# A change to a kernel

A Trainium2 kernel in Tile. Each change is traced through the code before it is run; then its result is given, and at the end why.

## The reference

~~~python
import jax, jax.numpy as jnp
from jax import lax
import numpy as np
D_MODEL = 1024
BATCH = 1
SEQ = 256
DEPTH = 2
CHUNK = 64
D_MIX = D_MODEL
POOL_WINDOWS = (2, 4, 8, 16)
N_POOL_GROUPS = len(POOL_WINDOWS)
D_POOL = D_MIX // 4
POOL_GC = D_POOL // N_POOL_GROUPS
D_SGU = D_MIX // 2
SGU_HEADS = 4
SGU_HD = D_SGU // SGU_HEADS
SGU_BLOCK = 128
D_CONV = D_MIX - D_POOL - D_SGU
CONV_W = 3
D_IN = D_POOL + 2 * D_SGU + 3 * D_CONV
SPLITS = (D_POOL, D_POOL + D_SGU, D_POOL + 2 * D_SGU, D_POOL + 2 * D_SGU + D_CONV, D_POOL + 2 * D_SGU + 2 * D_CONV)
D_FF = (7 * D_MODEL) // 2
N_EXPERTS = 8
TOP_K = 2
N_DENSE = (DEPTH + 1) // 2
N_MOE = DEPTH // 2
EPS = 1e-6
kernel_name = "hybrid_pool_sgu_shortconv_moe"
def rmsnorm(x, g):
    xf = x.astype(jnp.float32)
    y = xf * lax.rsqrt(jnp.mean(xf * xf, axis=-1, keepdims=True) + EPS)
    return (y * g.astype(jnp.float32)).astype(x.dtype)
def layernorm(x, g, b):
    xf = x.astype(jnp.float32)
    mu = jnp.mean(xf, axis=-1, keepdims=True)
    var = jnp.mean(jnp.square(xf - mu), axis=-1, keepdims=True)
    y = (xf - mu) * lax.rsqrt(var + EPS)
    return (y * g.astype(jnp.float32) + b.astype(jnp.float32)).astype(x.dtype)
def swiglu(h, w_gate, w_up, w_down):
    return (jax.nn.silu(h @ w_gate) * (h @ w_up)) @ w_down
def pool_mixer(a, pool_w, pool_scale):
    bsz, seq, _ = a.shape
    af = a.astype(jnp.float32).reshape(bsz, seq, N_POOL_GROUPS, POOL_GC)
    cs = jnp.cumsum(af, axis=1)
    pos = jnp.arange(seq)
    outs = []
    for g, w in enumerate(POOL_WINDOWS):
        c = cs[:, :, g]
        c_prev = jnp.pad(c, ((0, 0), (w, 0), (0, 0)))[:, :seq]
        count = jnp.minimum(pos + 1, w).astype(jnp.float32)[None, :, None]
        outs.append((c - c_prev) / count - af[:, :, g])
    d = jnp.stack(outs, axis=2).astype(a.dtype)
    y = jnp.einsum("bsgc,gcd->bsgd", d, pool_w)
    return y.reshape(bsz, seq, D_POOL) * pool_scale
def sgu_mixer(u, v, ln_g, ln_b, w_s, b_s):
    bsz, seq, _ = u.shape
    n_blk = seq // SGU_BLOCK
    vn = layernorm(v, ln_g, ln_b).reshape(bsz, n_blk, SGU_BLOCK, SGU_HEADS, SGU_HD)
    cid = jnp.arange(SGU_BLOCK) // CHUNK
    mask = (cid[:, None] >= cid[None, :]).astype(w_s.dtype)
    mixed = jnp.einsum("hij,bnjhc->bnihc", w_s * mask, vn) + b_s.T[None, None, :, :, None]
    return u * mixed.reshape(bsz, seq, D_SGU)
def short_conv_mixer(gb, gc, xc, conv_w):
    z = gc * xc
    zc = lax.conv_general_dilated(
        z, conv_w[:, None, :], window_strides=(1,), padding=[(CONV_W - 1, 0)],
        dimension_numbers=("NWC", "WIO", "NWC"), feature_group_count=D_CONV)
    return gb * zc
def token_mixer(h, w_in, pool_w, pool_scale, sgu_ln_g, sgu_ln_b, sgu_w, sgu_b, conv_w, group_g, w_out):
    p = h @ w_in
    a, u, v, gb, gc, xc = jnp.split(p, list(SPLITS), axis=-1)
    y_a = pool_mixer(a, pool_w, pool_scale)
    y_b = sgu_mixer(u, v, sgu_ln_g, sgu_ln_b, sgu_w, sgu_b)
    y_c = short_conv_mixer(gb, gc, xc, conv_w)
    y = jnp.concatenate([
        rmsnorm(y_a, group_g[:D_POOL]),
        rmsnorm(y_b, group_g[D_POOL:D_POOL + D_SGU]),
        rmsnorm(y_c, group_g[D_POOL + D_SGU:]),
    ], axis=-1)
    return y @ w_out
def moe_ffn(h, router_w, router_b, w_gate, w_up, w_down):
    bsz, seq, d = h.shape
    t = h.reshape(bsz * seq, d)
    logits = t.astype(jnp.float32) @ router_w.astype(jnp.float32) + router_b.astype(jnp.float32)
    top_v, top_i = lax.top_k(logits, TOP_K)
    gates = jax.nn.softmax(top_v, axis=-1)
    combine = jnp.sum(jax.nn.one_hot(top_i, N_EXPERTS, dtype=jnp.float32) * gates[..., None], axis=1)
    out = jnp.zeros((bsz * seq, d), jnp.float32)
    for e in range(N_EXPERTS):
        y_e = swiglu(t, w_gate[e], w_up[e], w_down[e])
        out = out + combine[:, e:e + 1] * y_e.astype(jnp.float32)
    return out.astype(h.dtype).reshape(bsz, seq, d)
def setup_inputs(seed: int = 0) -> dict:
    key = jax.random.key(seed)
    ks = jax.random.split(key, 24)
    def nrm(k, shape, scale):
        return jax.random.normal(k, shape, jnp.float32) * scale
    return {
        "x": nrm(ks[0], (BATCH, SEQ, D_MODEL), 1.0),
        "norm1_g": 1.0 + nrm(ks[1], (DEPTH, D_MODEL), 0.05),
        "w_in": nrm(ks[2], (DEPTH, D_MODEL, D_IN), D_MODEL ** -0.5),
        "pool_w": nrm(ks[3], (DEPTH, N_POOL_GROUPS, POOL_GC, POOL_GC), POOL_GC ** -0.5),
        "pool_scale": 1.0 + nrm(ks[4], (DEPTH, D_POOL), 0.1),
        "sgu_ln_g": 1.0 + nrm(ks[5], (DEPTH, D_SGU), 0.05),
        "sgu_ln_b": nrm(ks[6], (DEPTH, D_SGU), 0.02),
        "sgu_w": nrm(ks[7], (DEPTH, SGU_HEADS, SGU_BLOCK, SGU_BLOCK), SGU_BLOCK ** -0.5),
        "sgu_b": 1.0 + nrm(ks[8], (DEPTH, SGU_HEADS, SGU_BLOCK), 0.05),
        "conv_w": nrm(ks[9], (DEPTH, CONV_W, D_CONV), CONV_W ** -0.5),
        "group_g": 1.0 + nrm(ks[10], (DEPTH, D_MIX), 0.05),
        "w_out": nrm(ks[11], (DEPTH, D_MIX, D_MODEL), D_MIX ** -0.5),
        "norm2_g": 1.0 + nrm(ks[12], (DEPTH, D_MODEL), 0.05),
        "ffn_w_gate": nrm(ks[13], (N_DENSE, D_MODEL, D_FF), D_MODEL ** -0.5),
        "ffn_w_up": nrm(ks[14], (N_DENSE, D_MODEL, D_FF), D_MODEL ** -0.5),
        "ffn_w_down": nrm(ks[15], (N_DENSE, D_FF, D_MODEL), D_FF ** -0.5),
        "router_w": nrm(ks[16], (N_MOE, D_MODEL, N_EXPERTS), D_MODEL ** -0.5),
        "router_b": nrm(ks[17], (N_MOE, N_EXPERTS), 0.01),
        "moe_w_gate": nrm(ks[18], (N_MOE, N_EXPERTS, D_MODEL, D_FF), D_MODEL ** -0.5),
        "moe_w_up": nrm(ks[19], (N_MOE, N_EXPERTS, D_MODEL, D_FF), D_MODEL ** -0.5),
        "moe_w_down": nrm(ks[20], (N_MOE, N_EXPERTS, D_FF, D_MODEL), D_FF ** -0.5),
        "final_g": 1.0 + nrm(ks[21], (D_MODEL,), 0.05),
    }
def reference(x, norm1_g, w_in, pool_w, pool_scale, sgu_ln_g, sgu_ln_b, sgu_w, sgu_b, conv_w,
              group_g, w_out, norm2_g, ffn_w_gate, ffn_w_up, ffn_w_down, router_w, router_b,
              moe_w_gate, moe_w_up, moe_w_down, final_g):
    for l in range(DEPTH):
        h = rmsnorm(x, norm1_g[l])
        x = x + token_mixer(h, w_in[l], pool_w[l], pool_scale[l], sgu_ln_g[l], sgu_ln_b[l],
                            sgu_w[l], sgu_b[l], conv_w[l], group_g[l], w_out[l])
        h = rmsnorm(x, norm2_g[l])
        j = l // 2
        if l % 2 == 0:
            x = x + swiglu(h, ffn_w_gate[j], ffn_w_up[j], ffn_w_down[j])
        else:
            x = x + moe_ffn(h, router_w[j], router_b[j], moe_w_gate[j], moe_w_up[j], moe_w_down[j])
    return rmsnorm(x, final_g)
_drawn_inputs = setup_inputs
def setup_inputs(seed=0):
    import zlib
    import numpy as np
    out = dict(_drawn_inputs(seed))
    spreads = {}
    factors = {'sgu_ln_b': 3.386, 'router_b': 4.577}
    for name, (base, spread) in spreads.items():
        noise = np.random.default_rng([zlib.crc32(name.encode()), seed]).standard_normal(out[name].shape)
        drawn = base * np.exp(spread * noise) if base else spread * noise
        out[name] = __import__('jax').numpy.asarray(drawn.astype(out[name].dtype))
    for name, factor in factors.items():
        out[name] = (out[name] * factor).astype(out[name].dtype)
    return out
~~~

## The kernel

This version passes the check below. Parts that the changes do not touch are left out, as marked.

~~~python
from contextlib import ExitStack
import concourse.bass as bass
import concourse.tile as tile
from concourse import mybir
from concourse._compat import with_exitstack
F32 = mybir.dt.float32
F32R = mybir.dt.float32r
BF16 = mybir.dt.bfloat16
I32 = mybir.dt.int32
AF = mybir.ActivationFunctionType
ALU = mybir.AluOpType
AX = mybir.AxisListType
PSUM = bass.MemoryType.PSUM
P = 128
D = 1024
T = 256
NB = T // P
KD = D // P
FF = 3584
NPAN = FF // 512
NE = 8
EPS = 1e-6
PAD = 16
OFF = 1000.0
NEG = -3.0e38
C_PS, C_CW, C_GA, C_GC, C_SB, C_RW = 0, 4, 16, 20, 24, 32
# ... lines 27 to 33 stand in the diff
                 w_in, w_out, w_gate, w_up, w_down, m_gate, m_up, m_down, out):
    nc = tc.nc
    NRAW, NWC, NWH = 7, 5, 8
    cst = ctx.enter_context(tc.tile_pool(name="cst", bufs=1))
    wp = ctx.enter_context(tc.tile_pool(name="wp", bufs=2))
    sb = ctx.enter_context(tc.tile_pool(name="sb", bufs=2))
    mxs = ExitStack()
    mx = mxs.enter_context(tc.tile_pool(name="mx", bufs=1))
    ps = ctx.enter_context(tc.tile_pool(name="ps", bufs=4, space=PSUM))
    def bank(tag, name):
        return ps.tile([P, 512], F32, tag=tag, name=name)
# ... lines 45 to 48 left out
    def panel_steps(n_exp):
        steps = []
        if n_exp == 1:
            flat = [(0, n) for n in range(NPAN)]
        else:
            flat = [(2 * p + j, n) for p in range(n_exp // 2) for n in range(NPAN) for j in range(2)]
# ... lines 55 to 65 left out
    def add_ffn(steps, g, u, d):
        for kind, e, n in steps:
            src = {"G": g, "U": u, "D": d}[kind]
# ... lines 69 to 73 left out
    moe0 = 2 * len(order)
    add_ffn(moe_steps, m_gate, m_up, m_down)
    NW = len(order)
    extra = []
    HALF = (0, 2 * NW - 1)
    raws, conv, pos, slots = {}, {}, [0, 0, 0], {}
# ... lines 80 to 87 left out
    def w_dma(j, between=None):
        while pos[0] < min(j, NW):
            i = pos[0]
            tag, bufs = raw_tag(i)
# ... lines 92 to 105 left out
    def w_conv(j, eng=None):
        while pos[1] < min(j, 2 * NW):
            i = pos[1]
            w_dma(i // 2 + 1)
            r = raws[i // 2][:, (i % 2) * 1024:(i % 2 + 1) * 1024]
            h = wp.tile([P, 1024], F32R, tag="wh", name=f"wh{i}", bufs=NWH)
            lo = wp.tile([P, 1024], F32R, tag="wl", name=f"wl{i}", bufs=NWC)
            for q in [slice(0, 512), slice(512, 1024)] if i in HALF else [slice(0, 1024)]:
                nc.scalar.copy(h[:, q], r[:, q])
            e = eng or nc.vector
            cut = 704 if i >= 2 * NW - 4 else 1024
            e.tensor_tensor(lo[:, :cut], r[:, :cut], h[:, :cut].bitcast(F32), op=ALU.subtract)
            if cut < 1024:
                nc.gpsimd.tensor_tensor(lo[:, cut:], r[:, cut:], h[:, cut:].bitcast(F32), op=ALU.subtract)
            conv[i] = (h, lo)
            pos[1] += 1
            if i % 2:
                del raws[i // 2], r
    def piece(k, hold=False):
        i = pos[2]
        pos[2] += 1
        w_dma(NW)
# ... lines 128 to 134 stand in the diff
        first = pos[2]
        w_conv(first + NWC)
        return [piece(k, True) for _ in range(n)]
    def release(chain, n=NWC):
        with ExitStack() as st:
            for ins in chain:
                st.enter_context(tc.issue_after(ins.ins))
            w_conv(min(pos[2] + NWC, pos[1] + n))
    def mm3(o, xh, xl, wh, wl, start, stop):
        nc.tensor.matmul(o, xh, wh, start=start, stop=False)
        nc.tensor.matmul(o, xl, wh, start=False, stop=False)
        nc.tensor.matmul(o, xh, wl, start=False, stop=stop)
    xs = cst.tile([P, NB, D], F32, name="xs")
    con = cst.tile([P, N_CON], F32, name="con")
    par = cst.tile([P, C_WS], F32, name="par")
# ... lines 150 to 152 left out
    nc.scalar.dma_start(con[:, :P], consts[:, :P])
    nc.scalar.dma_start(par, params[:, :C_WS])
    w_dma(1, lambda: nc.sync.dma_start(xs[:, 0, 512:], x[:P, 512:]))
    nc.sync.dma_start(xs[:, 1], x[P:])
# ... lines 157 to 159 left out
    nc.sync.dma_start(con[:, P:], consts[:, P:K_RC])
    nc.sync.dma_start(rcnt, consts[:, K_RC:].rearrange("p (c t) -> p c t", c=2))
    def load_rows(l, eng):
        lnr = mx.tile([P, D], F32, tag="lnr", name=f"lnr{l}")
        eng.dma_start(lnr, rows[l].partition_broadcast(P))
        gbr = mx.tile([P, 512], F32, tag="gbr", name=f"gbr{l}")
        eng.dma_start(gbr, rows_s[l].partition_broadcast(P))
        return lnr, gbr
# ... lines 168 to 174 stand in the diff
    mhalf = cst.tile([P, 2], F32, name="mhalf")
    nc.vector.memset(mhalf, -0.5)
    nc.scalar.copy(mhalf[:, 1:2], mhalf[:, 0:1])
    ones_b = cst.tile([P, P], BF16, name="ones_b")
    nc.vector.memset(ones_b, 1.0)
    tri_b = cst.tile([P, P], BF16, name="tri_b")
    rwg = cst.tile([P, KD, NE], F32, name="rwg")
    def load_rest():
        nc.vector.tensor_copy(tri_b, con[:, K_TRI:K_TRI + P])
        nc.gpsimd.memset(wsT[64:, :, :, :64], 0.0)
        nc.vector.tensor_tensor(scg, par[:, C_PS:C_PS + 4], par[:, C_GA:C_GA + 4], op=ALU.mult)
        nc.vector.tensor_tensor(rwg, par[:, C_RW:C_RW + 64].rearrange("p (k e) -> p k e", k=KD),
                                par[:, C_N2 + 8:C_N2 + 16].unsqueeze(2).to_broadcast([P, KD, NE]), op=ALU.mult)
# ... lines 188 to 193 left out
    rb_t = cst.tile([P, NE], F32, name="rb_t")
    nc.gpsimd.dma_start(rb_t, rb.partition_broadcast(P))
    scg = cst.tile([P, 4], F32, name="scg")
    apad = mx.tile([P, 2, PAD + T], F32, name="apad")
    nc.gpsimd.memset(apad[:, :, :PAD], 0.0)
    s_t = mx.tile([P, 2, PAD + T], F32, name="s_t")
    nc.gpsimd.memset(s_t[:, :, :PAD], 0.0)
    t_t = mx.tile([P, 2, PAD + T], F32, name="t_t")
    nc.gpsimd.memset(t_t[:, :, :PAD], 0.0)
# ... lines 203 to 209 stand in the diff
        return (r, i) if ins else r
    last_junk = []
    def stats(b, nm, ins=False):
        junk = t2(f"junk{nm}{b}", BF16)
        last_junk[:] = [junk]
        ss = [col(f"ss{nm}{b}{i}") for i in range(2)]
        for i in range(2):
            q = slice(i * 512, (i + 1) * 512)
            nc.scalar.activation(junk, xs[:, b, q], AF.Square, scale=1.0 / 32.0, accum_out=ss[i])
        tot = col(f"tot{nm}{b}")
        nc.vector.scalar_tensor_tensor(tot, ss[0], EPS, ss[1], op0=ALU.add, op1=ALU.add)
        if ins:
            return (tot, *rstd_of(tot, f"rs{nm}{b}", True))
        return tot, rstd_of(tot, f"rs{nm}{b}")
    def transpose4(src, i, nm, tag="mm"):
# ... lines 225 to 231 left out
    def big(name, dt=F32R):
        return sb.tile([P, KD, T], dt, tag="big", name=name, bufs=4)
# ... lines 234 to 245 left out
    def token_products(acc, hT, lT, groups, between=None):
        k0 = 0
        for gi, n in enumerate(groups):
            ws = group(2, n) if n > 1 else [piece(2)]
            for b in range(NB):
                tk = slice(b * P, (b + 1) * P)
                for j in range(2 * n):
                    kk = k0 + j
                    wh, wl = ws[j // 2]
# ... lines 255 to 258 left out
    def channel_products(acc, hT, lT):
        for c in range(2):
            wh, wl = piece(8)
# ... lines 262 to 277 left out
    def mixer(l, hT, lT, tots, rss, after):
        def token_panel(nm, tag):
            acc = [bank(tag, f"{nm}{l}{b}") for b in range(NB)]
            token_products(acc, hT, lT, (3, 1) if nm == "v" else (1, 1, 1, 1))
            return acc
        def channel_panel(nm, tag="mm"):
# ... lines 284 to 307 left out
        us = []
# ... lines 309 to 369 left out
        py = bank("dn", f"py{l}").rearrange("p (c t) -> p c t", c=2)
# ... lines 371 to 400 left out
        def project(acc, b, k, w, first, last):
            wh, wl = w
# ... lines 403 to 425 left out
        if l == 1:
            mxs.close()
            extra[:] = [ctx.enter_context(tc.tile_pool(name="wx", bufs=1)), pos[0]]
# ... lines 429 to 444 left out
    def dense_ffn(hT, lT, rss, after):
        gact, hTs, acc = {}, {}, {}
# ... lines 447 to 449 left out
        for kind, e, n in dense_steps:
            last = n == NPAN - 1
            if kind == "G" and n == 0:
                pp = [bank("mm", f"G0{b}") for b in range(NB)]
                token_products(pp, hT, lT, (3, 1))
                gs = []
                for b in range(NB):
                    gt = t2(f"sg0{b}")
# ... lines 458 to 460 left out
            elif kind == "G":
                for i in range(2):
                    pp = channel_products(bank("mm", f"G{n}{i}"), hT, lT)
                    gt = t2(f"sg{n}{i}")
# ... lines 465 to 467 left out
            elif kind == "U":
                for i in range(2):
                    pp = channel_products(bank("mm", f"U{n}{i}"), hT, lT)
                    if n == 0:
# ... lines 472 to 476 left out
                        gt = t2(f"sgT{i}")
                        nc.vector.tensor_tensor(v(gt), v(pt), rB, op=ALU.mult)
                    else:
                        gt = gact.pop((n, i))
                        nc.gpsimd.tensor_tensor(v(gt), v(gt), rB, op=ALU.mult)
                    nc.vector.tensor_tensor(gt, gt, pp, op=ALU.mult)
                    hh, hl = t2(f"hh{n}{i}", F32R), t2(f"hl{n}{i}", F32R)
                    split(hh, hl, gt)
                    hTs[n, i] = (v(hh), v(hl))
            else:
# ... lines 487 to 491 left out
                for g in (1, 3) if last else (1, 1, 1, 1):
                    ws = group(1, g) if g > 1 else [piece(1)]
                    for b in range(NB):
                        tk = slice(b * P, (b + 1) * P)
                        for j, (wh, wl) in enumerate(ws):
                            hh, hl = hTs[n, (k0 + j) // 2]
                            c = (k0 + j) % 2
                            for i in range(2):
                                q = slice(i * 512, (i + 1) * 512)
                                mm3(acc[b, i], hh[:, c, tk], hl[:, c, tk], wh[:, 0, q], wl[:, 0, q],
                                    n == 0 and k0 + j == 0, last and k0 + j == 3)
                        if last and k0 > 0:
                            with tc.high_priority():
                                for i in range(2):
                                    q = slice(i * 512, (i + 1) * 512)
                                    nc.vector.tensor_tensor(xs[:, b, q], acc[b, i], xs[:, b, q], op=ALU.add)
                            release(after(b))
                    k0 += g
    posm = cst.tile([P, NB, NE, 2], F32, name="posm")
# ... lines 511 to 517 stand in the diff
    rank = cst.tile([P, NB, NE], F32, name="rank")
    selb = cst.tile([P, NB, NE], BF16, name="selb")
    rsx = cst.tile([P, NB, 2], F32R, name="rsx")
    last_pow = []
    def route_block(b, xh, xl):
        pts = [transpose4(xs[:, b], i, f"r{b}{i}") for i in range(2)]
        xT = []
        for i in range(2):
            t = t2(f"rT{b}{i}")
            if i == 0:
                nc.scalar.copy(t, pts[i])
            else:
                nc.vector.tensor_copy(t, pts[i])
            xT.append(t.rearrange("p (c t) -> p c t", c=4))
        _, rs, pw = stats(b, "r", True)
# ... lines 533 to 542 left out
        gt = sb.tile([P, NE, NE], F32, tag="r64", name=f"r_gt{b}", bufs=2)
        eq = sb.tile([P, NE, NE], F32, tag="r64", name=f"r_eq{b}", bufs=2)
        nc.vector.tensor_tensor(gt, li, lj, op=ALU.is_gt)
        nc.vector.tensor_tensor(eq, li, lj, op=ALU.is_equal)
        nc.vector.tensor_tensor(eq, eq, tri8, op=ALU.mult)
        nc.vector.tensor_tensor(gt, gt, eq, op=ALU.add)
# ... lines 549 to 559 left out
        for _ in range(n):
            nc.tensor.matmul(pw, ones_b, last_junk[0], start=True, stop=True)
    def route_slots():
        pr = bank("mm", "prank")
# ... lines 564 to 574 left out
    def route_rest(pr):
        def s8(name):
            return cst.tile([P, NB, NE], F32, name=name)
        def s1(name):
            return cst.tile([P, NB, 1], F32, name=name)
        tmp, hot = s8("r_tmp"), [s8("r_o0"), s8("r_o1")]
        mx = [s1("r_m0"), s1("r_m1")]
        for r in range(2):
            nc.vector.tensor_scalar(hot[r], rank, float(r), None, op0=ALU.is_equal)
            nc.vector.tensor_tensor(tmp, hot[r], lg, op=ALU.mult)
            nc.vector.tensor_reduce(mx[r], tmp, axis=AX.X, op=ALU.add)
        ex, den, p1, p2 = s1("r_ex"), s1("r_den"), s1("r_p1"), s1("r_p2")
        nc.vector.tensor_tensor(ex, mx[1], mx[0], op=ALU.subtract)
        nc.scalar.activation(ex, ex, AF.Exp)
        nc.vector.tensor_scalar(den, ex, 1.0, None, op0=ALU.add)
        nc.vector.reciprocal(p1, den)
        nc.vector.tensor_tensor(p2, ex, p1, op=ALU.mult)
        comb = s8("r_comb")
        nc.vector.tensor_tensor(comb, hot[0], p1.to_broadcast([P, NB, NE]), op=ALU.mult)
        nc.vector.tensor_tensor(tmp, hot[1], p2.to_broadcast([P, NB, NE]), op=ALU.mult)
        nc.vector.tensor_tensor(comb, comb, tmp, op=ALU.add)
        nc.vector.tensor_copy(combx[:, :, :, 0], comb)
        nc.vector.tensor_tensor(combx[:, :, :, 1], comb, combx[:, :, :, 0].bitcast(F32), op=ALU.subtract)
        cm = cst.tile([P, 1], F32, name="r_cm")
        nc.vector.tensor_reduce(cm, pr[:, 16:24], axis=AX.X, op=ALU.max)
        nc.vector.tensor_copy(cmax, cm)
    def one_hot(p, nm):
        S = sb.tile([P, NB, 2, P], F32R, tag="S", name=f"S{nm}{p}", bufs=1)
# ... lines 603 to 608 left out
    def one_hot_T(S, e, nm):
        return slot_rest(slot_products(S, e, nm), e, nm)
    def slot_products(S, e, nm):
        j = e % 2
        pst = bank("mm", f"pst{nm}")
        for b in range(NB):
            nc.tensor.transpose(pst[:, b * P:(b + 1) * P], S[:, b, j].bitcast(F32), ident)
        for b in range(NB):
            nc.tensor.matmul(pst[:, T:T + 2], S[:, b, j], rsx[:, b], start=b == 0, stop=b == 1)
        for b in range(NB):
            nc.tensor.matmul(pst[:, T + 2:T + 4], S[:, b, j], combx[:, b, e], start=b == 0, stop=b == 1)
        return pst
    def slot_rest(pst, e, nm):
        ST = sb.tile([P, NB, P], F32R, tag="ST", name=f"ST{nm}", bufs=4)
        nc.scalar.copy(ST, pst[:, :T].rearrange("p (b t) -> p b t", b=NB))
        pv = pst[:, T:T + 4].rearrange("p (s h) -> p s h", h=2)
        rh = sb.tile([P, 2], F32, tag="rh", name=f"rh{nm}", bufs=2)
# ... lines 626 to 636 stand in the diff
        gather_low(px, i, X)
    def gather_products(S, xh, xl, i, nm, tag):
        px = bank(tag, f"px{nm}{i}").rearrange("p (c j t) -> p c j t", c=2, j=2)
        for c in range(2):
            q = slice((i * 2 + c) * P, (i * 2 + c + 1) * P)
            for b in range(NB):
                r = S[:, b].rearrange("p j t -> p (j t)")
                o = px[:, c].rearrange("p j t -> p (j t)")
                nc.tensor.matmul(o, xh[:, b, q], r, start=b == 0, stop=False)
                nc.tensor.matmul(o, xl[:, b, q], r, start=False, stop=b == 1)
        return px
# ... lines 648 to 670 stand in the diff
        nc.vector.scalar_tensor_tensor(yl, acc, rs[:, 1:2], yh.bitcast(F32), op0=ALU.mult, op1=ALU.subtract)
        return yh, yl
    def scatter(ys, i, nm):
        q = slice(i * 512, (i + 1) * 512)
        for b in range(NB):
            po = bank("mm", f"po{nm}{b}{i}")
            for m, (ST, y) in enumerate(ys):
                nc.tensor.matmul(po, ST[:, b], y[0], start=m == 0, stop=False)
                nc.tensor.matmul(po, ST[:, b], y[1], start=False, stop=m == len(ys) - 1)
# ... lines 680 to 687 stand in the diff
            before.setdefault(n, []).extend(todo)
        def pe_on(n, *todo):
            behind.setdefault(n, []).extend(todo)
        def next_piece(k):
            now[0] += 1
            for f in before.pop(now[0], []):
                f()
            return piece(k)
        def piece_done():
# ... lines 697 to 729 stand in the diff
            X[p] = x_tiles(p, "e")
        def third(e, todo):
            with tc.If(cnt[e] > 64):
                for o, a, w in todo:
                    mm(o, a, w, start=False, stop=False)
        def splits(m, i, s):
            y = {}
            def high():
                y["h"] = t2(f"yhe{m}{i}", F32R)
                nc.scalar.activation(y["h"], acc[m][i], AF.Copy, scale=rs[m][:, 1:2])
            def low():
                y["l"] = t2(f"yle{m}{i}", F32R)
                nc.vector.scalar_tensor_tensor(y["l"], acc[m][i], rs[m][:, 1:2], y["h"].bitcast(F32),
                                               op0=ALU.mult, op1=ALU.subtract)
            on(s, high)
            on(s + 1, low)
            return y
        def scatters(ys, i, s, nm):
            q = slice(i * 512, (i + 1) * 512)
            for b in range(NB):
                o = {}
                def products(b=b, o=o):
                    o["p"] = bank("mm", f"po{nm}{b}{i}")
                    for k, (m, y) in enumerate(ys):
                        mm(o["p"], ST[m][:, b], y["h"], start=k == 0, stop=False)
                        mm(o["p"], ST[m][:, b], y["l"], start=False, stop=k == len(ys) - 1)
                def add(b=b, o=o):
                    nc.vector.tensor_tensor(xs[:, b, q], o.pop("p"), xs[:, b, q], op=ALU.add)
                pe_on(s + b, products)
                on(s + b + 2, add)
        def chunk(p, i, s):
            o = {}
            def products():
                o["p"] = gather_products(Sp[p], xh, xl, i, f"e{p}", "mm")
            pe_on(s, products)
            on(s + 1, lambda: gather_high(o["p"], i, X[p]))
            on(s + 2, lambda: gather_low(o.pop("p"), i, X[p]))
        def slots(p, s):
            for j in range(2):
                e, o = 2 * p + j, {}
# ... lines 770 to 776 stand in the diff
            begin(0)
            for i in range(4):
                gather(Sp[0], xh, xl, i, X[0], "e0", "dn")
            nc.vector.tensor_scalar(heavy, light, -1.0, 1.0, op0=ALU.mult, op1=ALU.add)
            nc.vector.tensor_copy(cnti, pr[:, 16:24])
# ... lines 782 to 790 stand in the diff
            p, j = e // 2, e % 2
            pp = bank("mm", f"{kind}e{e}{n}")
            todo = []
# ... lines 794 to 860 stand in the diff
                    elif 2 <= n < 6:
                        chunk(p + 1, n - 2, s + D0 + 1)
                    elif n == 6:
                        for m in range(2):
                            on(s + G0 + 2 + 2 * m, lambda e=e, p=p, m=m: fold_high(X[p + 1], e + 1 + m))
                            on(s + G0 + 3 + 2 * m, lambda e=e, p=p, m=m: fold_low(X[p + 1], e + 1 + m))
                        slots(p + 1, s + D0)
                if j == 1 and n == 0 and p > 0:
                    for i in range(2):
                        ys = [(m, splits(m, i, s + (U0 + 1 if i else G0 + 1))) for m in (e - 3, e - 2)]
                        scatters(ys, i, s + (D0 if i else U0), f"e{e}")
                if e == NE - 1 and n == 5:
                    fin = extra[0].tile([P, D], F32, tag="rx", name="fin", bufs=1)
                    nc.scalar.dma_start(fin, rows[2].partition_broadcast(P))
                    fin_row[:] = [fin[:, :512], fin[:, 512:]]
# ... lines 876 to 882 stand in the diff
                scatters([(e - 1, splits(e - 1, i, now[0] + 1 + i))], i, now[0] + 2 + i, f"e{e - 1}")
            down_last(e, n)
            for k in sorted(set(before) | set(behind)):
                for f in behind.pop(k, []) + before.pop(k, []):
                    f()
    def finish(nm):
        q = [slice(i * 512, (i + 1) * 512) for i in range(2)]
        xg = []
        for b in range(NB):
            t = t2(f"xf{nm}{b}")
            nc.gpsimd.tensor_tensor(t, xs[:, b, q[0]], fin_row[0], op=ALU.mult)
            xg.append(t)
        junk = [t2(f"fj{nm}{i}", BF16) for i in range(2)]
        ss = [[col(f"fs{nm}{b}{i}") for i in range(2)] for b in range(NB)]
        for i in range(2):
            for b in range(NB):
                nc.scalar.activation(junk[i], xs[:, b, q[i]], AF.Square, scale=1.0 / 32.0, accum_out=ss[b][i])
        rs = []
        for b in range(NB):
            tot = col(f"ft{nm}{b}")
            nc.vector.scalar_tensor_tensor(tot, ss[b][0], EPS, ss[b][1], op0=ALU.add, op1=ALU.add)
            rs.append(rstd_of(tot, f"fr{nm}{b}"))
        for b in range(NB):
            o = [t2(f"o{nm}{b}{i}") for i in range(2)]
            nc.scalar.activation(o[0], xg[b], AF.Copy, scale=rs[b])
            nc.vector.scalar_tensor_tensor(o[1], xs[:, b, q[1]], rs[b], fin_row[1], op0=ALU.mult, op1=ALU.mult)
            for i in range(2):
                (nc.scalar if i else nc.sync).dma_start(out[b * P:(b + 1) * P, q[i]], o[i])
    def overflow(xh, xl):
        cm = nc.values_load(cmax[0:1, 0:1], min_val=0, max_val=T)
        with tc.If(cm > P):
            nc.vector.tensor_scalar(posm, posm, -float(P), None, op0=ALU.add)
            for e in range(NE):
                if e % 2 == 0:
                    S = one_hot(e // 2, "v")
# ... lines 918 to 924 stand in the diff
                    nc.sync.dma_start(r, src)
                    res = []
                    for i in range(2):
                        h = wp.tile([P, 1024], F32R, tag="wh", name="vwh", bufs=NWH)
                        lo = wp.tile([P, 1024], F32R, tag="wl", name="vwl", bufs=NWC)
                        split(h, lo, r[:, i * 1024:(i + 1) * 1024])
                        res.append((h.rearrange("p (k n) -> p k n", k=k), lo.rearrange("p (k n) -> p k n", k=k)))
                    return res
                for n in range(NPAN):
                    pp = []
                    for wsrc in (m_gate, m_up):
                        pq = bank("mm", f"vp{e}{n}")
                        pp.append(pq)
                        for kh in range(2):
                            ws = conv3(wsrc[(e * NPAN + n) * 2 + kh], 2)
# ... lines 940 to 946 stand in the diff
                    pt = transpose4(ht, 0, f"v{e}{n}").rearrange("p (c t) -> p c t", c=4)
                    hh = t2(f"vhh{e}{n}", F32R).rearrange("p (c t) -> p c t", c=4)
                    hl = t2(f"vhl{e}{n}", F32R).rearrange("p (c t) -> p c t", c=4)
                    split(hh, hl, pt)
                    for kb in range(2):
                        halves = e == NE - 1 and n == NPAN - 1
                        ws = conv3(m_down[(e * NPAN + n) * 2 + kb], 2 if halves else 1)
                        for j in range(4):
                            kk, i = (j, kb) if halves else (kb * 2 + j // 2, j % 2)
                            h, lo = (t[:, j % 2] if halves else t[:, 0, i * 512:(i + 1) * 512] for t in ws[j // 2])
                            mm3(acc[i], hh[:, kk], hl[:, kk], h, lo, n == 0 and kk == 0, n == NPAN - 1 and kk == 3)
                for i in range(2):
                    scatter([(ST, y_split(acc[i], rs, i, f"v{e}"))], i, f"v{e}")
# ... lines 960 to 971 left out
    hT, lT, st, after = entry("a", C_N1)
# ... lines 973 to 979 left out
    hT, lT, st, _ = nxt
    nxt = entry("c", C_N1 + 8)
    dense_ffn(hT, lT, of(st, 1), nxt[3])
    hT, lT, st, _ = nxt
    xh = sb.tile([P, NB, D], F32R, tag="big", name="xh", bufs=4)
    xl = sb.tile([P, NB, D], F32R, tag="big", name="xl", bufs=4)
# ... lines 986 to 990 left out
    with tc.high_priority():
        pr = route_slots()
# ... lines 993 to 997 left out
def kernel(**inputs):
# ... lines 999 to 1003 left out
    def up_blocks(w):
        n, _, c = w.shape
        a = w.reshape(n, 2, 4, P, c // 512, 512).transpose(0, 4, 1, 3, 2, 5)
        return cc(a).reshape(-1, P, 2048)
    def down_blocks(w):
        n, r, _ = w.shape
# ... lines 1010 to 1020 left out
    for l in range(2):
        for c in range(2):
            q = slice(c * P, (c + 1) * P)
# ... lines 1024 to 1028 left out
        par[:, C_SB + l * 4:C_SB + l * 4 + 4] = f["sgu_b"][l].T
    for c0, nm in ((C_N1, "norm1_g"), (C_N2, "norm2_g")):
        par[:, c0:c0 + 16] = f[nm].reshape(2, KD, P).transpose(2, 0, 1).reshape(P, 16)
    par[:, C_RW:C_RW + 64] = f["router_w"][0].reshape(KD, P, NE).transpose(1, 0, 2).reshape(P, 64)
    par[:, C_WS:] = f["sgu_w"].transpose(3, 0, 1, 2).reshape(P, -1)
    con = np.zeros((P, N_CON + 2 * T), np.float32)
    con[:, K_ID:K_ID + P] = np.eye(P)
# ... lines 1036 to 1042 stand in the diff
            con[h * 64:(h + 1) * 64, K_RC + c * T:K_RC + (c + 1) * T] = 1.0 / np.minimum(np.arange(T) + 1, win)
    ff_gate, ff_up = (np.concatenate([col_blocks(f[n][0, :, c:c + 256]) for c in range(0, FF, 256)])
                      for n in ("ffn_w_gate", "ffn_w_up"))
    ff_gate[:2] = up_blocks(f["ffn_w_gate"][:, :, :512])
    m_down = down_blocks(f["moe_w_down"][0])
    m_down[-2:] = cc(f["moe_w_down"][0, -1, -512:].reshape(4, P, 2, 512).transpose(2, 1, 0, 3)).reshape(2, P, 2048)
    arrays = {
        "x": f["x"].reshape(T, D),
        "rows": np.stack([np.concatenate([f["sgu_ln_g"][l], f["sgu_ln_b"][l]]) for l in range(2)]
# ... lines 1052 to 1054 left out
        "consts": con,
# ... lines 1056 to 1068 left out
    args = [nc.dram_tensor(k, v.shape, mybir.dt.from_np(v.dtype), kind="ExternalInput").ap()
            for k, v in arrays.items()]
    args.append(nc.dram_tensor("out_0_dram", (T, D), F32, kind="ExternalOutput").ap())
# ... lines 1072 to 1075 left out
~~~

## The check

Each version is built for the chip and then run in the instruction-level simulator with its race detector on. The run must end, and the outputs must be finite and agree with the reference within bounds. A version can fail by a data race, a semaphore race, a deadlock, NaN or inf, wrong values, a read of memory that it has not written, or a refusal by the build. The simulator fills memory that was never written with NaN and refuses most reads of bytes that still belong to an earlier tile. Tile gives a tile its slot at its first write; tiles of one tag take their slots in the order in which the code first writes them, while other ready work may be reordered; a deadlock over slots is found when the kernel is built.

## Change 1, to the kernel above

~~~diff
--- before.py
+++ after.py
@@ -27,7 +27,7 @@
 C_N1, C_N2 = 96, 112
 C_WS = 128
 N_PAR = C_WS + 2 * 4 * P
-K_ID, K_IO, K_TRI, K_T8, K_SW, K_RC = 0, P, 2 * P, 3 * P, 3 * P + 64, 4 * P + 64
+K_ID, K_IO, K_TRI, K_T8, K_SW, K_RC = 0, P, 2 * P, 3 * P, 3 * P + 64, 4 * P
 N_CON = K_RC
 @with_exitstack
 def trunk_kernel(ctx, tc, x, rows, rows_s, params, consts, pool_w, rb,
@@ -128,7 +128,7 @@
         if hold:
             assert i < pos[1]
         else:
-            w_conv(i + NWC)
+            w_conv(min(i + NWC, i - (i - moe0) % 4 + NWH) if i >= moe0 else i + NWC)
         h, lo = conv.pop(i)
         return (h.rearrange("p (k n) -> p k n", k=k), lo.rearrange("p (k n) -> p k n", k=k))
     def group(k, n):
@@ -168,7 +168,7 @@
     mix_rows = [load_rows(0, nc.sync)]
     ident = con[:, K_ID:K_ID + P]
     iotam = con[:, K_IO:K_IO + P]
-    swap = con[:, K_SW:K_SW + P]
+    pairs = con[:, K_SW:K_SW + 64]
     tri8 = con[:, K_T8:K_T8 + 64].rearrange("p (j i) -> p j i", j=8)
     ones = mx.tile([P, P], F32, name="ones")
     nc.vector.memset(ones, 1.0)
@@ -203,7 +203,7 @@
     def col(name):
         return sb.tile([P, 1], F32, tag="col", name=name, bufs=24)
     def t2(name, dt=F32):
-        return sb.tile([P, 512], dt, tag="t2", name=name, bufs=10)
+        return sb.tile([P, 512], dt, tag="t2", name=name, bufs=6)
     def rstd_of(ms, name, ins=False):
         r = col(name)
         i = nc.gpsimd.tensor_tensor(r, ms, mhalf[:, :1], op=ALU.pow)
@@ -511,7 +511,6 @@
     combx = cst.tile([P, NB, NE, 2], F32R, name="combx")
     light = cst.tile([P, NE], F32, name="light")
     heavy = cst.tile([P, NE], F32, name="heavy")
-    nlight = cst.tile([P, NE], F32, name="nlight")
     cnti = cst.tile([P, NE], I32, name="cnti")
     cmax = cst.tile([P, 1], I32, name="cmax")
     lg = cst.tile([P, NB, NE], F32, name="lg")
@@ -626,11 +625,7 @@
         rs = sb.tile([P, 2], F32, tag="rsl", name=f"rsl{nm}", bufs=4)
         nc.vector.tensor_copy(rh, pv[:, :, 0])
         nc.vector.tensor_tensor(rs, rh, pv[:, :, 1], op=ALU.add)
-        et = sb.tile([P, P], F32, tag="et", name=f"et{nm}", bufs=1)
-        nc.vector.scalar_tensor_tensor(et, swap, light[:, e:e + 1], ident, op0=ALU.mult, op1=ALU.add)
-        E = sb.tile([P, P], F32, tag="E", name=f"E{nm}", bufs=4)
-        nc.vector.tensor_scalar(E, et, rs[:, :1], None, op0=ALU.mult)
-        return ST, rs, E
+        return ST, rs
     def gather(S, xh, xl, i, X, nm, tag="mm"):
         px = gather_products(S, xh, xl, i, nm, tag)
         gather_high(px, i, X)
@@ -648,23 +643,23 @@
     def gather_high(px, i, X):
         for c in range(2):
             g = par[:, C_N2 + 8 + i * 2 + c:C_N2 + 9 + i * 2 + c]
-            nc.scalar.activation(X[0][:, i * 2 + c], px[:, c], AF.Copy, scale=g)
+            nc.scalar.activation(X[0][:, :, i * 2 + c], px[:, c], AF.Copy, scale=g)
     def gather_low(px, i, X):
         for c in range(2):
             g = par[:, C_N2 + 8 + i * 2 + c:C_N2 + 9 + i * 2 + c]
-            nc.vector.scalar_tensor_tensor(X[1][:, i * 2 + c], px[:, c], g,
-                                           X[0][:, i * 2 + c].bitcast(F32), op0=ALU.mult, op1=ALU.subtract)
+            nc.vector.scalar_tensor_tensor(X[1][:, :, i * 2 + c], px[:, c], g,
+                                           X[0][:, :, i * 2 + c].bitcast(F32), op0=ALU.mult, op1=ALU.subtract)
     def fold_high(X, e):
-        q = (slice(None), slice(None), e % 2, slice(64, P))
+        q = (slice(None), e % 2, slice(None), slice(64, P))
         nc.scalar.activation(X[0][q], X[0][q].bitcast(F32), AF.Copy, scale=heavy[:, e:e + 1])
     def fold_low(X, e):
-        q = (slice(None), slice(None), e % 2, slice(64, P))
+        q = (slice(None), e % 2, slice(None), slice(64, P))
         nc.vector.scalar_tensor_tensor(X[0][q], X[1][q].bitcast(F32), light[:, e:e + 1], X[0][q].bitcast(F32),
                                        op0=ALU.mult, op1=ALU.add)
     def x_tiles(p, nm):
         if p % 2 and nm == "e":
-            return [extra[0].tile([P, KD, 2, P], F32R, tag="xo", name=f"x{nm}{p}{i}", bufs=2) for i in range(2)]
-        return [sb.tile([P, KD, 2, P], F32R, tag="big", name=f"x{nm}{p}{i}", bufs=4) for i in range(2)]
+            return [extra[0].tile([P, 2, KD, P], F32R, tag="xo", name=f"x{nm}{p}{i}", bufs=2) for i in range(2)]
+        return [sb.tile([P, 2, KD, P], F32R, tag="big", name=f"x{nm}{p}{i}", bufs=4) for i in range(2)]
     def y_split(acc, rs, i, nm):
         yh, yl = t2(f"yh{nm}{i}", F32R), t2(f"yl{nm}{i}", F32R)
         nc.scalar.activation(yh, acc, AF.Copy, scale=rs[:, 1:2])
@@ -680,8 +675,13 @@
             nc.vector.tensor_tensor(xs[:, b, q], po, xs[:, b, q], op=ALU.add)
     fin_row = []
     def moe(xh, xl, pr):
-        gs, us, hTs, acc = {}, {}, {}, {}
-        X, ST, rs, E, Sp, cnt = {}, {}, {}, {}, {}, {}
+        acc = {}
+        gs, us, hf = (sb.tile([P, w], F32, tag=m, name=m, bufs=1) for m, w in (("gs", 512), ("us", 512), ("hf", 256)))
+        hh, hl = (sb.tile([P, 512], F32R, tag=m, name=m, bufs=1) for m in ("hh", "hl"))
+        def cols(t, w):
+            return t.rearrange("p (c t) -> p c t", t=w)
+        X, ST, rs, Sp, cnt, cntA, cntD = {}, {}, {}, {}, {}, {}, {}
+        EN = mybir.EngineType
         mm = nc.tensor.matmul
         before, behind, now = {}, {}, [-1]
         def on(n, *todo):
@@ -697,33 +697,34 @@
             for f in behind.pop(now[0], []):
                 f()
         def turn(e, n, s, pe, late):
-            b = {}
             def turned():
-                g, u = gs.pop((e, n)), us.pop((e, n))
-                b["g"], b["u"] = bank("mm", f"gt{e}{n}"), bank("mm", f"ut{e}{n}")
-                for src, o in ((g, b["g"]), (u, b["u"])):
-                    for c in range(4):
-                        q = slice(c * P, (c + 1) * P)
-                        mm(o[:, q], src[:, q], E[e], start=True, stop=True)
-            def silu():
-                b["sg"] = t2(f"esg{e}{n}")
-                nc.scalar.activation(b["sg"], b.pop("g"), AF.Silu)
-            def times():
-                b["h"] = t2(f"eh{e}{n}")
-                nc.vector.tensor_tensor(b["h"], b.pop("u"), b.pop("sg"), op=ALU.mult)
-            def high():
-                b["hh"] = t2(f"ehh{e}{n}", F32R)
-                nc.scalar.copy(b["hh"], b["h"])
-            def low():
-                b["hl"] = t2(f"ehl{e}{n}", F32R)
-                nc.vector.tensor_tensor(b["hl"], b["h"], b["hh"].bitcast(F32), op=ALU.subtract)
-            def fold_h():
-                hh, hl, h = (b.pop(k).rearrange("p (c t) -> p c t", c=4) for k in ("hh", "hl", "h"))
-                nc.vector.scalar_tensor_tensor(hh[:, :, 64:], hh[:, :, 64:].bitcast(F32), nlight[:, e:e + 1],
-                                               h[:, :, 64:], op0=ALU.mult, op1=ALU.add)
-                hTs[e, n] = (hh, hl)
+                with tc.If(cnt[e] > 64) as c:
+                    for i in range(4):
+                        q = slice(i * P, (i + 1) * P)
+                        nc.tensor.transpose(turn_t[:, q], gs[:, q], ident)
+                with c.Else():
+                    for i in range(8):
+                        mm(turn_t[:, i * 64:(i + 1) * 64], (us if i > 3 else gs)[:, i % 4 * P:(i % 4 + 1) * P], pairs,
+                           start=True, stop=True)
+            def first():
+                with tc.If(cntA[e] > 64) as c:
+                    nc.scalar.copy(hh, turn_t)
+                with c.Else():
+                    nc.scalar.activation(hf, turn_t[:, :256], AF.Silu)
+            def second():
+                with tc.If(cntD[e] > 64) as c:
+                    nc.vector.tensor_tensor(hl, turn_t, hh.bitcast(F32), op=ALU.subtract)
+                with c.Else():
+                    nc.vector.tensor_tensor(hf, turn_t[:, 256:], hf, op=ALU.mult)
+            def third_():
+                with tc.If(cntA[e] <= 64):
+                    nc.scalar.copy(cols(hh, P)[:, :, :64], cols(hf, 64))
+            def fourth():
+                with tc.If(cntD[e] <= 64):
+                    nc.vector.tensor_tensor(cols(hh, P)[:, :, 64:], cols(hf, 64), cols(hh, P)[:, :, :64].bitcast(F32),
+                                            op=ALU.subtract)
             pe_on(s + pe, turned)
-            for d, f in zip(late, (silu, times, high, low, fold_h)):
+            for d, f in zip(late, (first, second, third_, fourth)):
                 on(s + d, f)
         def begin(p):
             Sp[p] = one_hot(p, "e")
@@ -770,7 +771,7 @@
                 def products(e=e, o=o):
                     o["p"] = slot_products(Sp[p], e, f"e{e}")
                 def rest(e=e, o=o):
-                    ST[e], rs[e], E[e] = slot_rest(o.pop("p"), e, f"e{e}")
+                    ST[e], rs[e] = slot_rest(o.pop("p"), e, f"e{e}")
                 pe_on(s + 2 * j, products)
                 on(s + 2 * j + 1, rest)
         with tc.high_priority():
@@ -782,9 +783,15 @@
             for e in range(2):
                 fold_high(X[0], e)
                 fold_low(X[0], e)
-        nc.vector.tensor_scalar(nlight, light, -1.0, None, op0=ALU.mult)
         for e in range(NE):
-            cnt[e] = nc.values_load(cnti[0:1, e:e + 1], engines=[mybir.EngineType.PE], min_val=0, max_val=T)
+            cnt[e], cntA[e], cntD[e] = (nc.values_load(cnti[0:1, e:e + 1], engines=[t], min_val=0, max_val=T)
+                                        for t in (EN.PE, EN.Activation, EN.DVE))
+        turn_t = bank("mm", "turn_t")
+        nc.vector.memset(turn_t, 0.0)
+        for t in (gs, us, hf):
+            nc.gpsimd.memset(t, 0.0)
+        for t in (hh, hl):
+            nc.gpsimd.tensor_copy(t, gs)
         flat = [(e, n) for kind, e, n in moe_steps if kind == "G"]
         G0, U0, D0 = 0, 4, 8
         def gate_up(kind, e, n):
@@ -794,67 +801,71 @@
             for kh in range(4):
                 wh, wl = next_piece(2)
                 for k in range(2):
-                    mm(pp, X[p][0][:, kh * 2 + k, j], wh[:, k], start=kh + k == 0, stop=False)
-                    todo.append((pp, X[p][1][:, kh * 2 + k, j], wh[:, k]))
+                    mm(pp, X[p][0][:, j, kh * 2 + k], wh[:, k], start=kh + k == 0, stop=False)
+                    todo.append((pp, X[p][1][:, j, kh * 2 + k], wh[:, k]))
                 for k in range(1 if kh == 3 else 2):
-                    mm(pp, X[p][0][:, kh * 2 + k, j], wl[:, k], start=False, stop=False)
+                    mm(pp, X[p][0][:, j, kh * 2 + k], wl[:, k], start=False, stop=False)
                 if kh < 3:
                     piece_done()
             third(e, todo)
-            mm(pp, X[p][0][:, KD - 1, j], wl[:, 1], start=False, stop=True)
+            mm(pp, X[p][0][:, j, KD - 1], wl[:, 1], start=False, stop=True)
             piece_done()
-            t = t2(f"e{kind}{e}{n}")
-            nc.scalar.copy(t, pp)
-            (gs if kind == "G" else us)[e, n] = t
+            if kind == "G":
+                with tc.If(cntA[e] > 64) as c:
+                    nc.scalar.activation(gs, pp, AF.Silu, scale=rs[e][:, :1])
+                with c.Else():
+                    nc.scalar.activation(gs, pp, AF.Copy, scale=rs[e][:, :1])
+                return
+            with tc.If(cntA[e] <= 64):
+                nc.scalar.activation(us, pp, AF.Copy, scale=rs[e][:, :1])
+            with tc.If(cntD[e] > 64):
+                nc.vector.scalar_tensor_tensor(gs, pp, rs[e][:, :1], gs, op0=ALU.mult, op1=ALU.mult)
         def down(e, n):
             if n == 0:
                 acc[e] = [bank("dn", f"edn{e}{i}") for i in range(2)]
-            hh, hl = hTs.pop((e, n))
             todo = []
             for kk in range(4):
                 wh, wl = next_piece(1)
                 for i in range(2):
                     q = slice(i * 512, (i + 1) * 512)
-                    mm(acc[e][i], hh[:, kk], wh[:, 0, q], start=n == 0 and kk == 0, stop=False)
-                    todo.append((acc[e][i], hl[:, kk], wh[:, 0, q]))
+                    mm(acc[e][i], cols(hh, P)[:, kk], wh[:, 0, q], start=n == 0 and kk == 0, stop=False)
+                    todo.append((acc[e][i], cols(hl, P)[:, kk], wh[:, 0, q]))
                 if kk < 3:
                     for i in range(2):
-                        mm(acc[e][i], hh[:, kk], wl[:, 0, i * 512:(i + 1) * 512], start=False, stop=False)
+                        mm(acc[e][i], cols(hh, P)[:, kk], wl[:, 0, i * 512:(i + 1) * 512], start=False, stop=False)
                     piece_done()
             third(e, todo)
             for i in range(2):
-                mm(acc[e][i], hh[:, 3], wl[:, 0, i * 512:(i + 1) * 512], start=False, stop=n == NPAN - 1)
+                mm(acc[e][i], cols(hh, P)[:, 3], wl[:, 0, i * 512:(i + 1) * 512], start=False, stop=n == NPAN - 1)
             piece_done()
         def down_last(e, n):
-            hh, hl = hTs.pop((e, n))
             for i in range(2):
                 todo = []
                 for j2 in range(2):
                     wh, wl = next_piece(2)
                     for k in range(2):
                         kk = j2 * 2 + k
-                        mm(acc[e][i], hh[:, kk], wh[:, k], start=False, stop=False)
-                        todo.append((acc[e][i], hl[:, kk], wh[:, k]))
+                        mm(acc[e][i], cols(hh, P)[:, kk], wh[:, k], start=False, stop=False)
+                        todo.append((acc[e][i], cols(hl, P)[:, kk], wh[:, k]))
                     for k in range(2 - j2):
-                        mm(acc[e][i], hh[:, j2 * 2 + k], wl[:, k], start=False, stop=False)
+                        mm(acc[e][i], cols(hh, P)[:, j2 * 2 + k], wl[:, k], start=False, stop=False)
                     if j2 == 0:
                         piece_done()
                 third(e, todo)
-                mm(acc[e][i], hh[:, 3], wl[:, 1], start=False, stop=True)
+                mm(acc[e][i], cols(hh, P)[:, 3], wl[:, 1], start=False, stop=True)
                 piece_done()
                 y = y_split(acc[e][i], rs[e], i, f"e{e}")
                 scatter([(ST[e], y)], i, "l")
-        EN = mybir.EngineType
         with tc.manual_schedule(engines={EN.PE, EN.Activation, EN.DVE, EN.SP}):
             for it, (e, n) in enumerate(flat):
                 p, j = e // 2, e % 2
                 s = now[0] + 1
                 last = it == len(flat) - 1
                 if it > 0:
-                    turn(*flat[it - 1], s, G0, (G0 + 1, G0 + 2, G0 + 3, U0, U0 + 1))
+                    turn(*flat[it - 1], s, G0, (G0 + 1, G0 + 2, G0 + 3, U0))
                 if it == 0:
-                    on(s + G0 + 2, lambda: route_rest(pr))
-                    slots(0, s + U0)
+                    on(s + G0, lambda: route_rest(pr))
+                    slots(0, s + G0)
                 if j == 1 and p + 1 < NE // 2:
                     if n == 1:
                         on(s + D0, lambda p=p: begin(p + 1))
@@ -876,7 +887,7 @@
                 gate_up("G", e, n)
                 gate_up("U", e, n)
                 if last:
-                    turn(e, n, s, D0, (D0 + 1, D0 + 1, D0 + 2, D0 + 3, D0 + 3))
+                    turn(e, n, s, D0, (D0 + 1, D0 + 1, D0 + 2, D0 + 3))
                 if it > 0:
                     down(*flat[it - 1])
             for i in range(2):
@@ -918,7 +929,7 @@
                     X = x_tiles(e // 2, "v")
                     for i in range(4):
                         gather(S, xh, xl, i, X, f"v{e}")
-                ST, rs, _ = one_hot_T(S, e, f"v{e}")
+                ST, rs = one_hot_T(S, e, f"v{e}")
                 acc = [bank("dn", f"vdn{e}{i}") for i in range(2)]
                 def conv3(src, k):
                     r = wp.tile([P, 2048], F32, tag="raw", name="vraw", bufs=NRAW)
@@ -940,7 +951,7 @@
                             for k in range(4):
                                 kk = kh * 4 + k
                                 h, lo = ws[k // 2]
-                                mm3(pq, X[0][:, kk, e % 2], X[1][:, kk, e % 2], h[:, k % 2], lo[:, k % 2], kk == 0, kk == KD - 1)
+                                mm3(pq, X[0][:, e % 2, kk], X[1][:, e % 2, kk], h[:, k % 2], lo[:, k % 2], kk == 0, kk == KD - 1)
                     gt, ht = t2(f"vsg{e}{n}"), t2(f"vh{e}{n}")
                     nc.scalar.activation(gt, pp[0], AF.Silu, scale=rs[:, :1])
                     nc.vector.scalar_tensor_tensor(ht, pp[1], rs[:, :1], gt, op0=ALU.mult, op1=ALU.mult)
@@ -1036,7 +1047,7 @@
     con[:, K_IO:K_IO + P] = np.arange(P) - OFF
     con[:, K_T8:K_T8 + 64] = np.tril(np.ones((8, 8)), -1).reshape(1, 64)
     con[:, K_TRI:K_TRI + P] = np.triu(np.ones((P, P)), 1)
-    con[:, K_SW:K_SW + P] = np.roll(np.eye(P), 64, axis=1)
+    con[:, K_SW:K_SW + 64] = np.tile(np.eye(64), (2, 1))
     for c in range(2):
         for h in range(2):
             win = 2 ** (1 + c * 2 + h)
~~~

### Trace

1. Hunks in order.
   - Constants: `K_RC` becomes 4P = 512, and the table at `K_SW` is 64 wide.
   - `piece`: new bound on `w_conv`, tags `wh` and `wl`.
   - `swap` becomes `pairs`, [P, 64].
   - `t2` goes from 10 slots to 6.
   - `nlight`, `et` and `E` go.
   - X tiles change from [P, KD, 2, P] to [P, 2, KD, P] in gather, fold, gate and overflow.
   - `moe`: single tiles `gs`, `us`, `hf`, `hh`, `hl`, and `turn` is rewritten with branches.
   - `turn_t` holds one `mm` bank; counts are loaded on three engines; memsets are added.
   - `gate_up`, `down`, `down_last` use the single tiles.
   - `slots(0)` and `route_rest` move to earlier steps, and `turn` loses its last step number.
   - Host side: `con` gets two stacked 64-wide identities.

2. Constants. `K_T8` spans 384 to 448, `K_SW` 448 to 512, and `K_RC` starts at 512 = `N_CON`. The load `con[:, P:]` from `consts[:, P:K_RC]` is 384 wide on both sides. `pairs[p, t]` is 1 where p mod 64 = t. No overlap.

3. `w_conv` bound. Let r = (i - moe0) % 4. The bound is min(i+5, i-r+8); for r = 0, 1, 2, 3 the second term is i+8, i+7, i+6, i+5. The minimum is i+5 every time, so the conversion schedule is what it was.

4. Is 6 enough for `t2` in the MoE? With `n == 0`, `splits` for i=0 writes two `h` at s+1 and two `l` at s+2. For i=1 two `h` come at s+5 while `products` for b=1 (behind s+5) still reads the first four: 4+2 = 6. The two `l` come at s+6, behind those products in program order, so they can get released slots. At the end, step 3 has six tiles, and the last `y_split` follows the products that free the first pair. In `finish`, two `xg`, two `junk` and two `o` make 6, and the next `o` can take released slots. In the dense part each panel holds four split tiles and `gact` two; the order of `dense_steps` and the mixer's tiles stand in left-out lines, so slot sufficiency there is undecided.

5. `mm` banks, 4 in all, `turn_t` taking one. At `n == 0`, steps s+4 to s+6: `pp` of U, `po` b=0, `po` b=1 and `turn_t` make 4; the G bank's reader is traced before U. At the start `pr` is last read by `route_rest` at step 0, before `pp`'s first matmul. Then `pp`, one `pst` and `turn_t` make 3. Enough banks.

6. X layout. `gather_high` writes `X[0][:, :, i*2+c]`, shape [P, 2, 128], from `px[:, c]`, the same shape. Fold takes `[:, e%2, :, 64:]`, [P, 8, 64]. Gate reads `[:, j, kh*2+k]`, [P, 128]. Overflow reads `[:, e % 2, kk]`. All agree.

7. Arithmetic of the light branch. Formerly row p was scaled by `rs[p]`, then added to its partner through `E`. Now `activation(..., scale=rs[e][:, :1])` scales row p, and `pairs` adds rows t and t+64. Eight outputs of 64 fill 512 columns; each starts and stops alone, and `start=True` clears bits, not data, in the Trainium skill's PSUM page, so the finished columns survive. `hf` = silu(gate) times up; `hh[:, :, :64]` gets its high part and `hh[:, :, 64:]` the remainder, matching the old fold.

8. Heavy branch: `gs` = silu(G·rs), then times U·rs on VectorE, with one PSUM input. Four transposes give [columns, slots], and `hh` and `hl` are the split. Correct. `rs[0]` is set on step 1 and `rs[1]` on step 3, both before the `gate_up` evictions that need them. The initial contents come from the memsets and from `tensor_copy(t, gs)`, so neither branch reads unwritten bytes.

9. Reuse of single `gs`/`us`. In an ordinary iteration `turned` runs behind step s, while G rewrites `gs` after step s+3 and U rewrites `us` after s+7. Safe.

10. Reuse of single `hh`/`hl`, ordinary iteration. `first` is at s+1, `second` s+2, `third_` s+3, `fourth` s+4. The preceding `down` took steps s-4 to s-1, and the next takes s+8 to s+11. Each trip, for example it=1 with s=8 (it=0 has no down, so it ends at step 7), keeps write and read apart: `down(0,0)` reads at steps 16 to 19.

11. Last iteration, it=55, (e,n)=(7,6), previous (6,6). G takes s to s+3, U s+4 to s+7. Then `turn(e, n, s, D0, (D0 + 1, D0 + 1, D0 + 2, D0 + 3))` registers `first` and `second` at s+9, `third_` at s+10, `fourth` at s+11. After that `down(*flat[it - 1])` runs steps s+8 to s+11, reading `cols(hh, P)[:, kk]`. Does anything keep `hh` of (6,6) alive? Formerly `hTs.pop((e, n))` handed `down` its own tiles and `high()` created fresh ones. Now both name the same `hh`.

12. Run it. Step s+8: kk=0 reads (6,6); behind it PE turns (7,6) into `turn_t`. `next_piece` for kk=1 calls the s+9 list before returning. If expert 7 is heavy, `nc.scalar.copy(hh, turn_t)` replaces all of `hh`, and `hl` follows. Then kk=1, 2, 3 multiply expert 7's hidden values by expert 6's down weights, and, if expert 6 is heavy too, `third` reads expert 7's `hl` even for kk=0. If expert 7 is light, step s+10 overwrites columns :64 of every chunk before kk=2, and s+11 overwrites 64: before kk=3. Then kk=2 and kk=3 are wrong.

13. Do dependencies rescue it? They order accesses as the code states them: kk=0's read, the overwrite, kk=1's read. The old value is gone, and no copy exists. This is ordered, so neither a race nor a cycle follows: the overwrite waits only for earlier work. All values are finite.

14. Size: at least two of the four 128-row chunks of one of expert 6's seven panels are multiplied with another expert's activations, added through `acc[6]` into every token routed to expert 6. That is a finite error of a sizeable share of that expert's output. `down_last` afterwards reads (7,6) correctly.

15. Remaining: branches on `cntA` and `cntD` enclose work of their own engine only. How the builder balances their semaphores is not printed. Space: added 2+2+1+2+2 = 9 KiB per partition; removed 8 KiB of `t2`, 2 KiB of `E` and 0.5 KiB of `et`, so the pool shrinks.

16. Weighing: the fault of steps 11 to 13 is certain on every schedule and in both branches. The open points are `t2` at 6 slots in left-out dense and mixer code, which could stop the build with a deadlock, and the builder's handling of the new branches. Neither is shown by a printed line. The forecast is a finished run with finite, wrong outputs for tokens of expert 6.

Verdict before the run: it gives wrong values (chance of passing: 6 in 100).

### Result

The version gave wrong values.

~~~text
output 0 (1, 256, 1024): relative error 3.148e-02 (under 2e-2 is asked for); farthest at (0, 168, 107): 0.29764315485954285 for -0.08892438560724258
~~~

## Trying a fix

Steps 11 and 12 found it: relative error 3.148e-02 against 2e-2 is finite and wrong, as when `turn` of (7,6) replaces `hh` and `hl` inside `down(6, 6)`. With the one tile pair kept, a repair must start the replacement after that last read; retiming the one call needs no second tile pair.

~~~diff
--- before.py
+++ after.py
@@ -888,5 +888,5 @@
                 gate_up("U", e, n)
                 if last:
-                    turn(e, n, s, D0, (D0 + 1, D0 + 1, D0 + 2, D0 + 3))
+                    turn(e, n, s, D0 + 3, (D0 + 4, D0 + 4, D0 + 4, D0 + 4))
                 if it > 0:
                     down(*flat[it - 1])
~~~

The transposes now follow `down(6, 6)` in step s+11, and all four writers run in order at s+12, before the first product of `down_last`. So each read finds its own panel. Tile counts stay the same, and the ordered waits point only backwards, so no slot deadlock is expected. The remaining risk is a second numerical fault in the branches or the light path, hidden by this one; the traced arithmetic there agrees. Chance of passing: 90 in 100.

The patched version passed the check.

The pass confirms that moving the last `turn` behind `down(6, 6)` removes the wrong values, and it showed no second fault; the patched version was not run on a chip. The patch cures the fault. It gives up the overlap of that one `turn` with steps s+9 to s+11 of `down`; the single tiles and the branches stay.

## Why change 1 failed

A single tile holds one value, so its next write must be stated after the last read that needs the old one. Tile keeps the stated order and cannot restore that value, so no race is reported. Before change 1, `hTs[e, n]` kept each panel in fresh tiles of its own, so an early `turn` did no harm. A chip would be harmed too: the code orders the overwrite before the remaining reads, so the sum is wrong there as well (not run).

The trace in hindsight. The verdict before the run was right. Steps 11 and 12 decided it, and both hold: step 11 found the shared tiles, step 12 followed both branches. The space sum of step 15 recounts to 9 KiB added and 10.5 KiB removed, and the bound of step 3 to i+5 for all four remainders.

Step 4 left the six `t2` slots undecided for dense and mixer code, on left-out lines; step 15 left open how branches on several engines are handled. The patched version keeps both `bufs=6` and those branches and passes, so neither stops the build or spoils the check. The trace named no second fault, and the run showed none.

To carry over. When per-iteration tiles become one shared tile, trace the last trip separately: if its producer steps are moved to interleave with the previous item's consumer, list each overwrite against the reads that still follow it.
